# A change to a kernel

A Trainium2 kernel in Tile. Each change is traced through the code before it is run; then its result is given, and at the end why.

## The inputs

From the reference program:

~~~python
D_MODEL = 1024
BATCH = 1
SEQ = 1024
DEPTH = 2
N_A = DEPTH // 2
N_B = DEPTH - N_A
N_VRES = max(N_A - 1, 0)
HEAD_DIM = 64
N_HEADS = D_MODEL // HEAD_DIM
D_FF = 4 * D_MODEL
DECAY_LORA = 64
AAA_LORA = 64
MV_LORA = 32
GATE_LORA = 160
Q_BLOCK = 128
N_MOD = 6
NORM_EPS = 1e-6
GN_EPS = 64e-5
L2_EPS = 1e-12
kernel_name = 'yoco_rwkv7_fox_hybrid'
_drawn_inputs = setup_inputs
def setup_inputs(seed: int = 0) -> dict:
    key = jax.random.key(seed)
    keys = iter(jax.random.split(key, 48))
    f32 = jnp.float32
    def nrm(shape, scale):
        return jax.random.normal(next(keys), shape, f32) * scale
    def unif(shape, lo, hi):
        return jax.random.uniform(next(keys), shape, f32, lo, hi)
    D = D_MODEL
    return {
        'x': nrm((BATCH, SEQ, D), 1.0),
        'c': nrm((BATCH, D), 1.0),
        'mod_w': nrm((DEPTH, D, N_MOD * D), 0.2 * D ** -0.5),
        'mod_b': nrm((DEPTH, N_MOD * D), 0.01),
        'norm_mix_g': 1.0 + nrm((DEPTH, D), 0.02),
        'norm_mlp_g': 1.0 + nrm((DEPTH, D), 0.02),
        'mlp_up': nrm((DEPTH, D, D_FF), D ** -0.5),
        'mlp_down': nrm((DEPTH, D_FF, D), D_FF ** -0.5),
        'rw_mu': unif((N_A, 6, D), 0.0, 1.0),
        'rw_wr': nrm((N_A, D, D), D ** -0.5),
        'rw_wk': nrm((N_A, D, D), D ** -0.5),
        'rw_wv': nrm((N_A, D, D), D ** -0.5),
        'rw_wo': nrm((N_A, D, D), D ** -0.5),
        'rw_w0': unif((N_A, D), -6.0, 0.0),
        'rw_w1': nrm((N_A, D, DECAY_LORA), D ** -0.5),
        'rw_w2': nrm((N_A, DECAY_LORA, D), 0.1 * DECAY_LORA ** -0.5),
        'rw_a0': nrm((N_A, D), 0.1),
        'rw_a1': nrm((N_A, D, AAA_LORA), D ** -0.5),
        'rw_a2': nrm((N_A, AAA_LORA, D), 0.1 * AAA_LORA ** -0.5),
        'rw_g1': nrm((N_A, D, GATE_LORA), D ** -0.5),
        'rw_g2': nrm((N_A, GATE_LORA, D), GATE_LORA ** -0.5),
        'rw_kk': 0.85 + nrm((N_A, D), 0.02),
        'rw_ka': 1.0 + nrm((N_A, D), 0.02),
        'rw_rk': nrm((N_A, N_HEADS, HEAD_DIM), 0.1),
        'rw_lnw': 1.0 + nrm((N_A, D), 0.02),
        'rw_lnb': nrm((N_A, D), 0.01),
        'rw_v0': 1.0 + nrm((N_VRES, D), 0.02),
        'rw_v1': nrm((N_VRES, D, MV_LORA), D ** -0.5),
        'rw_v2': nrm((N_VRES, MV_LORA, D), 0.1 * MV_LORA ** -0.5),
        'kv_norm_g': 1.0 + nrm((D,), 0.02),
        'kv_mod_w': nrm((D, 2 * D), 0.2 * D ** -0.5),
        'kv_mod_b': nrm((2 * D,), 0.01),
        'kv_w': nrm((D, 2 * D + N_HEADS), D ** -0.5),
        'kv_fb': unif((N_HEADS,), 1.0, 5.0),
        'kv_kg': 1.0 + nrm((HEAD_DIM,), 0.02),
        'fx_wqg': nrm((N_B, D, 2 * D), D ** -0.5),
        'fx_qg': 1.0 + nrm((N_B, HEAD_DIM), 0.02),
        'fx_wo': nrm((N_B, D, D), D ** -0.5),
        'final_g': 1.0 + nrm((D,), 0.02),
    }
def setup_inputs(seed=0):
    import zlib
    import numpy as np
    out = dict(_drawn_inputs(seed))
    spreads = {}
    factors = {'norm_mix_g': 2.76,
     'rw_w1': 8.0,
     'rw_w2': 8.0,
     'rw_kk': 4.916,
     'rw_ka': 4.842,
     'rw_lnw': 5.403,
     'rw_lnb': 24.213,
     'kv_norm_g': 8.0,
     'kv_mod_b': 8.0,
     'kv_kg': 8.0,
     'fx_qg': 8.0,
     'final_g': 23.912,
     'norm_mlp_g': 3.259}
    for name, (base, spread) in spreads.items():
        noise = np.random.default_rng([zlib.crc32(name.encode()), seed]).standard_normal(out[name].shape)
        drawn = base * np.exp(spread * noise) if base else spread * noise
        out[name] = __import__('jax').numpy.asarray(drawn.astype(out[name].dtype))
    for name, factor in factors.items():
        out[name] = (out[name] * factor).astype(out[name].dtype)
    return out
~~~

## The kernel

This version passes the check below. Parts that the changes do not touch are left out, as marked.

~~~python
from contextlib import ExitStack
import concourse.bass as bass
import concourse.tile as tile
from concourse import mybir
F32 = mybir.dt.float32
F32R = mybir.dt.float32r
BF16 = mybir.dt.bfloat16
AF = mybir.ActivationFunctionType
ALU = mybir.AluOpType
AX = mybir.AxisListType
PSUM = bass.MemoryType.PSUM
T = 1024
HT = 512
D = 1024
KT = 8
NH = 16
HD = 64
# ... lines 18 to 55 left out
class K:
# ... lines 57 to 59 left out
    def tap(self, name, src):
        if name in self.dbg:
            self.nc.sync.dma_start(out=self.dbg[name], in_=src)
# ... lines 63 to 70 left out
    def bank(self):
        p, tag, n = self.banks[self.nbank % len(self.banks)]
        self.nbank += 1
        return p.tile([128, HT], F32, name=tag, tag=tag, bufs=n)
    def small(self):
        p, tag, n = self.smalls[self.nsmall % len(self.smalls)]
        self.nsmall += 1
        return p.tile([128, HT], F32, name=tag, tag=tag, bufs=n)
    def load_w(self, src, shape=(128, KT, 128)):
# ... lines 80 to 83 left out
        self.w_load = nc.sync.dma_start(out=raw, in_=src)
# ... lines 85 to 87 left out
    def mm3(self, ps, wh, wl, hs, k, first, last):
        mm = self.nc.tensor.matmul
        for p, (_, hh, hl) in zip(ps, hs):
            mm(out=p, lhsT=wh, rhs=hh[k], start=first, stop=False)
        for p, (_, hh, hl) in zip(ps, hs):
            mm(out=p, lhsT=wh, rhs=hl[k], start=False, stop=False)
        for p, (_, hh, hl) in zip(ps, hs):
            mm(out=p, lhsT=wl, rhs=hh[k], start=False, stop=last)
# ... lines 96 to 98 left out
    def beside(self, g, other, n):
        due = 0.0
        while True:
# ... lines 102 to 106 left out
            self.take(other, int(due))
            due -= int(due)
    def take(self, g, n):
        for _ in range(n):
            next(g, None)
    def proj(self, hs, src, mts, evac, lead=1):
        mts = list(mts)
        for g in [mts[:lead]] + [[m] for m in mts[lead:]]:
            w = [self.load_w(src(m)) for m in g]
            ps = [[self.bank() for _ in hs] for _ in g]
# ... lines 117 to 124 left out
    def split(self, out_h, out_l, src, eng=None):
        self.nc.scalar.copy(out=out_h, in_=src)
        (eng or self.nc.vector).tensor_tensor(out=out_l, in0=src, in1=out_h.bitcast(F32), op=ALU.subtract)
    def mod(self, src, n0, bcol, out):
        nc = self.nc
        mp, bufs, n = self.mod_pool
        for c in range(0, D, n):
            acc = mp.tile([128, n], F32, name="modacc", tag="modacc", bufs=2 if bufs > 5 else 1)
            for k in range(KT):
                w = mp.tile([128, n], F32, name="modw", tag="modw", bufs=bufs)
                self.mod_load = nc.sync.dma_start(out=w, in_=src[k * 128:(k + 1) * 128, n0 + c:n0 + c + n])
# ... lines 136 to 141 left out
            ps = self.small()
# ... lines 143 to 152 left out
    def gains(self, g, sc, out):
        self.nc.vector.scalar_tensor_tensor(out=out, in0=sc, scalar=1.0, in1=g, op0=ALU.add, op1=ALU.mult)
# ... lines 155 to 161 left out
    def rms_g(self, x, out, groups=(3, 7)):
        nc = self.nc
        ps = self.small()
# ... lines 165 to 177 left out
    def normed(self, x, rs, A, sh, hh, hl):
        nc = self.nc
        for k in range(KT):
            t = self.t()
            nc.vector.scalar_tensor_tensor(out=t, in0=x[k], scalar=A[:, k:k + 1], in1=rs, op0=ALU.mult, op1=ALU.mult)
            nc.scalar.activation(out=hh[k], in_=t, func=AF.Identity, bias=sh[:, k:k + 1])
            nc.vector.scalar_tensor_tensor(out=hl[k], in0=t, scalar=sh[:, k:k + 1], in1=hh[k].bitcast(F32), op0=ALU.add, op1=ALU.subtract)
    def pool(self, es, name, bufs=1, side="left", space=None):
        kw = dict(space=space) if space else {}
        return es.enter_context(self.tc.tile_pool(name=name, bufs=bufs, side=side, **kw))
    def run(self, stop=99):
        tc, nc, ap = self.tc, self.nc, self.ap
        V, S = nc.vector, nc.scalar
        with ExitStack() as es:
            cp = self.cp = self.pool(es, "const")
# ... lines 193 to 203 left out
            V.tensor_scalar(out=self.blk_m, in0=self.cst("blk"), scalar1=1.0 / HD, scalar2=None, op0=ALU.mult)
# ... lines 205 to 219 left out
            V.tensor_scalar(out=self.qg8, in0=self.col("qg"), scalar1=-HD ** -0.5, scalar2=None, op0=ALU.mult)
            self.md = cp.tile([128, 112], F32, name="md")
            self.A = cp.tile([128, 40], F32, name="A")
            self.G = cp.tile([128, 32], F32, name="G")
            dr = es.enter_context(tc.tile_pool(name="dram", bufs=1, space=bass.MemoryType.DRAM))
# ... lines 225 to 227 left out
            self.Vd = dt("Vd", [T, D])
# ... lines 229 to 233 left out
            self.Ld = dt("Ld", [2 * KT, 128, 8, HD])
            self.T16d = dt("T16d", [2 * KT, 2, 64, 256])
            self.gad = dt("gad", [128, T])
            self.tp = self.pool(es, "tmp", 4)
            self.wp = self.pool(es, "wring", 3)
            self.weng = nc.gpsimd
            pg = self.pool(es, "pg", space=PSUM)
            self.banks, self.nbank = [(pg, "pj", 2)], 0
            self.smalls, self.nsmall = [(pg, "pms", 1)], 0
            er = es.enter_context(ExitStack())
            zp = self.pool(er, "zp")
            self.zt = zp.tile([128, T], F32, name="zt")
            self.sv = zp.tile([128, KT, HD], F32, name="sv")
            self.pe = self.pool(er, "pe", space=PSUM)
            el = es.enter_context(ExitStack())
            rest, done, dense = self.phase_rwkv(el)
            units = self.phase_wkv(er, rest, done)
            e1 = es.enter_context(ExitStack())
            ed = es.enter_context(ExitStack())
            eg = es.enter_context(ExitStack())
            x = [None, None]
            wo = lambda m: ap["wo"][m]
            def beside():
                yield from dense
                el.close()
                self.xq = self.pool(e1, "x0", side="right")
# ... lines 260 to 262 left out
                    yield
                x[0] = self.load_x(self.xq, 0)
                hs = self.gated(0, self.hp)
                yield from self.proj([hs], wo, range(KT), self.residual(x, self.G[:, 0:8]), lead=2)
                yield from self.mlp(x, 0, (0,), self.hp, self.mid)
            m0 = beside()
            units(m0)
            xq, hp, md = self.xq, self.hp, self.mid
            er.close()
            if stop <= 2:
                return
            ex = es.enter_context(ExitStack())
# ... lines 275 to 281 stand in the diff
            hp1 = self.pool(eh, "hp1", 8)
            with ExitStack() as e2:
                self.mod_pool = self.pool(e2, "mp"), 2, D
                hs = self.gated(1, hp1)
                self.take(m0, self.ND[0])
                self.drain(self.proj([hs], wo, range(KT), self.residual(x, self.G[:, 0:8]), lead=2))
                m1 = self.mlp(x, 0, (1,), hp1, md)
                self.take(m1, 2)
                self.take(m0, self.ND[1])
                self.drain(m0)
                self.take(m1, 40)
                def mods():
                    for j in range(6):
                        yield from self.layer_mod(1, j)
                    for j in range(2):
                        yield from self.mod(ap["kvmodw"], j * D, PC["kvmodb"] + j * 8, self.md[:, 96 + j * 8:104 + j * 8])
                self.beside(mods(), m1, self.NMD)
                for o, j in ((16, 2), (24, 5)):
                    V.tensor_scalar(out=self.G[:, o:o + 8], in0=self.mdc(1, j), scalar1=1.0, scalar2=None, op0=ALU.add)
                self.gains(self.col("nmix1", 0, 8), self.mdc(1, 1), self.A[:, 16:24])
# ... lines 302 to 308 stand in the diff
                self.drain(m1)
            eg.close()
            for n in self.dbg:
                self.tap(n, getattr(self, n))
            if self.tap_x(x, stop, 3):
                ed.close()
                return
            ev = self.pool(e3, "evq", 2, side="right")
            def queries():
                yield from self.query(q0, ev)
                q1 = self.norm_half(x, 1, rs[1], self.A[:, 16:24], self.mdc(1, 0), hp)
                yield from self.query(q1, ev)
            q = queries()
            self.phase_kv(x, rs, kv, hp1, q, ev)
            eh.close()
            ex.close()
            if stop <= 4:
                return
            self.phase_fox(q, pg)
            e3.close()
            self.phase_out(x, hp, pg, es)
    def norm_half(self, x, j, rs, A, sh, hp):
        hh = [hp.tile([128, HT], F32R, name="hh", tag="hh") for k in range(KT)]
        hl = [hp.tile([128, HT], F32R, name="hl", tag="hl") for k in range(KT)]
        self.normed(x[j], rs, A, sh, hh, hl)
        return j, hh, hl
    N0 = 17
    NR = 4
# ... lines 337 to 343 stand in the diff
    NMA = 7
    KL = 4
    RP = 0
    MK = 0
# ... lines 348 to 360 stand in the diff
        if stop == at:
            for j in range(2):
                for k in range(KT):
                    self.nc.sync.dma_start(out=self.ap["out"][k][:, j * HT:(j + 1) * HT], in_=x[j][k])
        return stop == at
    def load_x(self, pool, j):
        x = [pool.tile([128, HT], F32, name=f"x{j}{k}") for k in range(KT)]
        for k in range(KT):
            self.nc.sync.dma_start(out=x[k], in_=self.ap["xT"][k][:, j * HT:(j + 1) * HT])
        return x
    def phase_rwkv(self, es):
        tc, nc, ap = self.tc, self.nc, self.ap
        V, S, G = nc.vector, nc.scalar, nc.gpsimd
        hp1 = self.pool(es, "h1", side="right")
        ev = self.pool(es, "ev", 2, side="right")
        xj = self.pool(es, "xj", 8, side="right")
# ... lines 377 to 386 left out
        eh = ExitStack()
# ... lines 388 to 393 left out
        G.memset(self.zt[64:65], 1.0)
        with ExitStack() as ex:
            xp = self.pool(ex, "xin")
            x = [self.load_x(xp, 0), None]
            rs = [xp.tile([128, HT], F32, name=f"rs{j}") for j in range(2)]
            def norm_g(j):
                for k in range(KT):
                    if j == 0:
                        G.memset(h[0][k][:, 0:1], 0.0)
                    else:
                        G.tensor_copy(out=h[1][k][:, 0:1], in_=h[0][k][:, HT:HT + 1])
                    t = self.t()
                    V.scalar_tensor_tensor(out=t, in0=x[j][k], scalar=self.A[:, k:k + 1], in1=rs[j], op0=ALU.mult, op1=ALU.mult)
                    S.activation(out=h[j][k][:, 1:], in_=t, func=AF.Identity, bias=self.mdc(0, 0)[:, k:k + 1])
                    yield
            with ExitStack() as e2:
                self.mod_pool = self.pool(e2, "mp", side="right"), self.NMA, D
                self.rms(x[0], rs[0], range(KT))
# ... lines 412 to 414 left out
            ex.enter_context(tc.issue_after(self.mod_load.ins))
            self.drain(norm_g(0))
            self.mod_pool = self.pool(eh, "mp2", side="right"), self.NMW, D
            def second():
                x[1] = self.load_x(xp, 1)
                yield from self.rms_g(x[1], rs[1])
                yield from norm_g(1)
            k = self.stream(h, 0, 2, xj, ev, al, self.KL)
            self.take(k, self.KA)
            k = self.both(self.lora_wa(h, 0, lw, al), k, 1)
            self.take(k, self.NS0)
            def mods():
                for i in (2, 3, 4, 5):
                    yield from self.layer_mod(0, i)
                V.tensor_scalar(out=self.G[:, 0:8], in0=self.mdc(0, 2), scalar1=1.0, scalar2=None, op0=ALU.add)
                V.tensor_scalar(out=self.G[:, 8:16], in0=self.mdc(0, 5), scalar1=1.0, scalar2=None, op0=ALU.add)
                self.gains(self.col("nmlp0", 0, 8), self.mdc(0, 4), self.A[:, 8:16])
            m = mods()
            if self.MK:
                with tc.issue_after(self.w_load.ins):
                    self.take(m, 2)
            self.beside(second(), k, self.NS)
            for _ in k:
                self.take(m, self.MK)
        r = self.stream(h, 0, 1, xj, ev, al)
        if self.RP:
            with tc.high_priority():
                self.take(r, 1)
            self.take(r, 16)
        else:
            self.take(r, 17)
        v = self.stream(h, 0, 0, xj, ev, al)
        def done():
            self.banks, self.smalls = banks, smalls
            self.take(v, self.N0)
            eh.close()
        def dense():
            yield from v
            yield from self.lora_wa(h, 1, lw, al)
            for i in (1, 2, 0):
                yield from self.stream(h, 1, i, xj, ev, al)
            yield from self.lora_g(h, 1, lw)
        def rest():
            for _ in self.both(self.lora_g(h, 0, lw), r, 3):
                self.take(m, 1)
# ... lines 460 to 462 left out
    def both(self, a, b, n):
        for _ in a:
            yield
            for _ in range(n):
                if next(b, 0) is None:
                    yield
        yield from b
    def lora_wa(self, h, j, lw, al):
        nc, S = self.nc, self.nc.scalar
        s = slice(j * HT, (j + 1) * HT)
        ps = self.bank()
# ... lines 474 to 479 left out
        S.activation(out=self.zt[0:64, s], in_=ps[0:64], func=AF.Tanh)
        S.copy(out=al[:, s], in_=ps[64:128])
    def lora_g(self, h, j, lw):
        nc, S = self.nc, self.nc.scalar
        s = slice(j * HT, (j + 1) * HT)
        ps = [self.bank() for _ in range(2)]
# ... lines 486 to 492 left out
        for a, p in ((g, ps[0]), (self.zt[96:128, s], ps[1][96:128])):
# ... lines 494 to 496 left out
    def stream(self, h, half, which, xj, ev, al, lead=2):
        nc, ap = self.nc, self.ap
        V, S, PE = nc.vector, nc.scalar, nc.tensor
        ident = self.cst("ident")
        j = half
        s = slice(j * HT, (j + 1) * HT)
        def e(n, b=2):
            return ev.tile([128, HT], F32, name=n, tag=n, bufs=b)
        def evac_v(m, j, ps):
# ... lines 506 to 508 left out
            pt = self.small()
            for i in range(4):
                PE.transpose(out=pt[:, i * 128:(i + 1) * 128], in_=v[:, i * 128:(i + 1) * 128], identity=ident)
            ptv = pt.rearrange("p (g c) -> p g c", c=HD)
            mean = ev.tile([128, 8], F32, name="vm", tag="vm")
            V.tensor_reduce(out=mean, in_=ptv, axis=AX.X, op=ALU.add)
            V.tensor_scalar(out=mean, in0=mean, scalar1=1.0 / HD, scalar2=None, op0=ALU.mult)
            vc = e("e1").rearrange("p (g c) -> p g c", c=HD)
            V.tensor_tensor(out=vc, in0=ptv, in1=mean[:, :, None].broadcast_to([128, 8, HD]), op=ALU.subtract)
            nc.sync.dma_start(
                out=self.Vd.rearrange("(a p) d -> p a d", p=128)[:, j * 4:(j + 1) * 4, m * 128:(m + 1) * 128],
# ... lines 520 to 524 left out
        st = []
        def evac_k(m, j, ps):
# ... lines 527 to 529 left out
            pn = self.small()
            PE.matmul(out=pn, lhsT=self.cst("blk"), rhs=kk, start=True, stop=True)
            V.tensor_scalar(out=kk, in0=pn, scalar1=1e-24, scalar2=None, op0=ALU.max)
            st.append((m, kr, kk))
            if len(st) < 2:
                return
            for m, kr, kk in st:
                S.activation(out=kk, in_=kk, func=AF.Ln)
            for m, kr, kk in st:
                S.activation(out=kk, in_=kk, func=AF.Exp, scale=-0.5)
            for m, kr, kk in st:
                a2, at, kp = ev.tile([64, 128], F32, name="a2", tag="a2"), e("e2", 1), e("e3", 1)
                nc.sync.dma_start(out=a2, in_=ap["a2"][m])
                pa = self.small()
                PE.matmul(out=pa, lhsT=a2, rhs=al[:, s], start=True, stop=True)
# ... lines 545 to 549 left out
                for dst, src in ((self.kkd, kk), (self.kpd, kp), (self.bd, at)):
                    nc.sync.dma_start(out=dst[m][:, s], in_=src)
            st.clear()
# ... lines 553 to 561 left out
        yield from self.proj([(j, hh, hl)], lambda m: ap[w][m], range(KT), evac, lead=lead)
    def shift(self, h):
        xx = self.t()
        self.nc.gpsimd.tensor_tensor(out=xx, in0=h[:, 0:HT], in1=h[:, 1:HT + 1], op=ALU.subtract)
        return xx
    def mix(self, h, xx, j, k):
        o = self.t()
        self.nc.vector.scalar_tensor_tensor(out=o, in0=xx, scalar=self.col("mu", j * 8 + k), in1=h[:, 1:HT + 1], op0=ALU.mult, op1=ALU.add)
        return o
    def phase_wkv(self, es, rest, done):
        tc, nc, ap = self.tc, self.nc, self.ap
        V, S, G, PE = nc.vector, nc.scalar, nc.gpsimd, nc.tensor
# ... lines 574 to 585 stand in the diff
        def erl(n, shape, bufs=2):
            return wa.tile(shape, F32, name=n, tag=n, bufs=bufs)
        def bank(n, bufs=1):
            return (self.pe if n == "pe" else pool["p"]).tile([128, 512], F32, name=n, tag=n, bufs=bufs)
        P = erl("P", [128, C, HD + 1], 1)
        V.memset(P[:, :, 0:1], 1.0)
        carry = erl("carry", [128, W], 1)
        V.memset(carry, 1.0)
        V.memset(carry[:, 0:W:HD], 0.0)
        mask = self.cst("mask")[:, None, :]
        c3 = lambda a: a.rearrange("p (c t) -> p c t", t=HD)
        def each(lhs, rhs, rows=64, r0=0, o0=0, n=64, ps=None):
            ps = ps if ps is not None else bank("pl", 2)
            for c in range(C):
                for e in range(2):
                    b, o = e * 64 + r0, e * 64 + o0
                    PE.matmul(out=ps[o:o + rows, c * n:(c + 1) * n], lhsT=lhs(b, c), rhs=rhs(b, c), start=True, stop=True)
                if c == 3 and n == 64:
                    yield
            yield
# ... lines 606 to 624 stand in the diff
            V.tensor_tensor_scan(out=Pi, data0=carry, data1=Pi, initial=0.0, op0=ALU.mult, op1=ALU.add)
            S.activation(out=P[:, :, 1:], in_=c3(Pi), func=AF.Exp, scale=-DECAY)
            S.activation(out=Pi, in_=Pi, func=AF.Exp, scale=DECAY)
            pc = erl("pc", [128, C], 3)
            G.tensor_copy(out=pc, in_=P[:, :, HD])
            V.scalar_tensor_tensor(out=bk[:, :, 0], in0=bk[:, :, 0], scalar=0.5, in1=c3(Pi), op0=ALU.mult, op1=ALU.mult)
            V.scalar_tensor_tensor(out=ar[:, 0], in0=ar[:, 0], scalar=-1.0, in1=P[:, :, 0:64], op0=ALU.mult, op1=ALU.mult)
            lb = erl("lb", [128, C, HD])
            ps = yield from each(lambda b, c: bk[b:b + 64, c, 0], lambda b, c: ar[b:b + 64, 0, c], ps=bank("pe"))
# ... lines 634 to 641 stand in the diff
            lblk = erl("lblk", [64, 16, 16], 1)
            for h in range(2):
                for b in range(4):
                    q, r = (h * 4 + b) * C, h * 64 + b * 16
                    nc.sync.dma_start(out=lblk[q:q + C], in_=self.Ld[u, r:r + 16, :, b * 16:(b + 1) * 16].rearrange("s c t -> c s t"))
            ti, tm = erl("ti", [64, 2, 16, 16], 1), erl("tm", [64, 64], 1)
            tT = ti[:, 1]
            G.memset(tT, 0.0)
            G.memset(tT.rearrange("p a b -> p (a b)")[:, 0:256:17], 1.0)
            for s in range(15):
                n = 15 - s
                t3 = tm[:, :n * (s + 1)].rearrange("p (a b) -> p a b", b=n)
                V.tensor_tensor(out=t3, in0=lblk[:, s:s + 1, s + 1:].broadcast_to([64, s + 1, n]), in1=tT[:, 0:s + 1, s:s + 1].broadcast_to([64, s + 1, n]), op=ALU.mult)
                V.tensor_tensor(out=tT[:, 0:s + 1, s + 1:], in0=tT[:, 0:s + 1, s + 1:], in1=t3, op=ALU.add)
            S.copy(out=ti[:, 0], in_=tT.rearrange("p a b -> p b a"))
            nc.sync.dma_start(out=self.T16d[u].rearrange("i q f -> q i f"), in_=ti.rearrange("p i a b -> p i (a b)"))
            w.update(ar=ar, bk=bk, lb=lb, pc=pc, kr=kr)
        def late(u, w):
            j, p, ts = where(u)
            ar, bk, lb = w["ar"], w["bk"], w["lb"]
            tt, ta = lng("tt", [128, C, HD]), lng("ta", [128, C, 32], 1)
            dn, dT = pool["d"][u % 2]
            for h in range(2):
                for b in range(4):
                    q, r = (h * 4 + b) * C, slice(h * 64 + b * 16, h * 64 + (b + 1) * 16)
# ... lines 667 to 674 stand in the diff
                for c in range(4):
                    for e in range(2):
                        PE.matmul(out=pss[e][:, c * 128:(c + 1) * 128], lhsT=bk[H[e], q * 4 + c].rearrange("p i t -> p (i t)"), rhs=ar[H[e], :, q * 4 + c], start=True, stop=True)
                    if c % 2:
                        yield
                for e in range(2):
                    V.tensor_tensor(out=sc[:, q * 4:(q + 1) * 4, e].rearrange("p c i t -> p c (i t)"), in0=pss[e].rearrange("p (c t) -> p c t", t=128),
                                    in1=mask.broadcast_to([128, 4, 128]), op=ALU.mult)
            ps = bank("pl", 2)
            for c in range(C):
                for e in range(2):
                    PE.matmul(out=ps[H[e], c * HD:(c + 1) * HD], lhsT=sc[64:128, c, e, 0], rhs=uv[64:128, c, e], start=True, stop=True)
                if c % 4 == 3:
                    yield
            xk = sc[:, :, 0, 0]
            S.copy(out=xk, in_=c3(ps))
            x1 = lng("x1", [128, C, HD], 1)
            ps = yield from each(lambda b, c: lb[b:b + 64, c], lambda b, c: dn[b:b + 64, c])
            V.tensor_tensor(out=x1, in0=ps, in1=self.cst("mask16")[:, None, :].broadcast_to([128, C, HD]), op=ALU.mult)
            ps = yield from each(lambda b, c: dT[b:b + 32, c, 0:32], lambda b, c: x1[b:b + 32, c, 0:32], rows=32, n=32)
            for e in range(2):
                r = slice(e * 64, e * 64 + 32)
# ... lines 697 to 703 stand in the diff
                S.copy(out=x2[r], in_=ps[r])
            ps = yield from each(lambda b, c: x2[b:b + 32, c], lambda b, c: tt[b:b + 32, c, 32:64], rows=32, r0=32, n=32)
            for e in range(2):
                r = slice(e * 64, e * 64 + 32)
                S.copy(out=tt[r, :, 32:64], in_=ps[r])
            bv = lng("bv", [128, W], 1)
            nc.sync.dma_start(out=two(bv), in_=pair(self.VTd, p, ts))
            ps = bank("pl", 2)
            PE.matmul(out=ps, lhsT=self.cst("blk"), rhs=w["kr"], start=True, stop=True)
            yield
            V.tensor_tensor(out=bv, in0=ps, in1=bv, op=ALU.mult)
            nc.sync.dma_start(out=pair(self.bvd, p, ts), in_=two(bv))
            bkt = lng("bkt", [128, C, 2, HD])
            for h, copy in ((0, S.copy), (4, V.tensor_copy)):
                ps = bank("pl", 2)
                for c in range(4):
                    PE.transpose(out=ps[:, c * 128:(c + 1) * 128], in_=bk[:, h + c].rearrange("p i t -> p (i t)"), identity=ident)
                yield
                copy(out=bkt[:, h:h + 4].rearrange("p c e d -> p (c e d)"), in_=ps)
            w.update(uv=uv, sc=sc, xk=xk, bkt=bkt, tt=tt)
        def chain(u, w):
# ... lines 725 to 784 stand in the diff
        self.ngated = 0
# ... lines 786 to 792 stand in the diff
            ps = self.small()
            PE.matmul(out=ps, lhsT=self.blk_m, rhs=rs, start=True, stop=True)
            yield
# ... lines 796 to 803 stand in the diff
                V.scalar_tensor_tensor(out=y[:, c], in0=y[:, c], scalar=self.col("lnw", p + q), in1=rs[:, c], op0=ALU.mult, op1=ALU.mult)
                V.scalar_tensor_tensor(out=y[:, c], in0=y[:, c], scalar=self.col("lnb", p + q), in1=bv[:, c], op0=ALU.add, op1=ALU.add)
                PE.matmul(out=ps[:, c], lhsT=g2[:, 0], rhs=ga, start=True, stop=False)
                PE.matmul(out=ps[:, c], lhsT=g2[96:128, 1], rhs=self.zt[96:128, ts], start=False, stop=True)
                yield
            V.tensor_tensor(out=y, in0=y, in1=ps, op=ALU.mult)
            nc.sync.dma_start(out=pair(self.yd, p, ts), in_=two(y))
            self.ngated += 1
        ws = [{} for _ in range(2 * KT)]
        def step(gens):
            for _ in range(self.NR):
                for g in gens:
# ... lines 816 to 819 left out
        def units(beside):
# ... lines 821 to 824 left out
            pool.update(s=self.pool(es, "wkv", 2), p=self.pool(es, "pm", space=PSUM))
            pool["d"] = [(pool["s"].tile([128, C, HD], F32, name=f"dn{i}", bufs=1), pool["s"].tile([128, C, HD], F32, name=f"dT{i}", bufs=1)) for i in range(2)]
            for pr in pool["d"]:
                for d in pr:
                    G.memset(d, 0.0)
            self.beside(late(0, ws[0]), beside, self.NP[2])
            last = iter(())
            for u in range(2 * KT):
# ... lines 833 to 840 left out
                gens = [[pg, self.PR, 0.0], [last, self.NG8 if u == 8 else self.NG, 0.0], [beside, self.NA if u < self.UA else self.NC if u < self.UC else self.NB, 0.0]]
                ch = chain(u, ws[u])
                while True:
                    with tc.high_priority():
                        ins = next(ch, None)
                    if ins is None:
                        break
                    with ExitStack() as ea:
                        for i in ins:
                            if i is not None and self.GATE:
                                ea.enter_context(tc.issue_after(i.ins))
                        step(gens)
                self.drain(pg)
                self.drain(last)
                last = gate(u, ws[u])
            self.drain(last)
# ... lines 857 to 870 left out
    def out_fox(self, x, j, hp):
# ... lines 872 to 878 left out
        yield from self.proj([(j, hh, hl)], lambda m: self.ap["fwo"][m], range(KT), self.residual(x, self.G[:, 16:24]))
    def mlp(self, x, l, js, hp, md):
        nc, ap = self.nc, self.ap
        hs = []
        for j in js:
            rs = md.tile([128, HT], F32, name="mr", tag="mr", bufs=2)
            yield from self.rms_g(x[j], rs)
            hs.append(self.norm_half(x, j, rs, self.A[:, 8 + 16 * l:16 + 16 * l], self.mdc(l, 3), hp))
        gain = self.G[:, 8 + 16 * l:16 + 16 * l]
# ... lines 888 to 896 left out
        def down(c):
            ms = [[(j, [mid[c * 2 + k, j][0] for k in range(2)], [mid[c * 2 + k, j][1] for k in range(2)]) for j in js]][0]
            evac = self.residual(x, gain)
            for q in range(2):
                wh, wl = self.load_w(ap["down"][l][c * 2 + q], (128, 2, 4, 128))
                for i in range(4):
                    ps = [self.bank() for _ in js]
# ... lines 904 to 913 left out
    def evac_norm(self, ev, dst, gain, n):
        nc = self.nc
        V, S, PE = nc.vector, nc.scalar, nc.tensor
        st = []
        def f(m, j, ps):
            sq = ev.tile([128, HT], F32, name="sq", tag="sq", bufs=3)
            S.activation(out=sq, in_=ps, func=AF.Square)
            pn = self.small()
            PE.matmul(out=pn, lhsT=self.blk_m, rhs=sq, start=True, stop=True)
            st.append((m, j, ps, pn, ev.tile([128, HT], F32, name="rn", tag="rn", bufs=3), sq))
            if len(st) < n:
                return
            for m, j, ps, pn, rn, sq in st:
                S.activation(out=rn, in_=pn, func=AF.Ln, bias=self.eps)
            for m, j, ps, pn, rn, sq in st:
                S.activation(out=rn, in_=rn, func=AF.Exp, scale=-0.5)
            for m, j, ps, pn, rn, sq in st:
# ... lines 931 to 934 left out
                for d, src in zip(dst, o):
                    nc.sync.dma_start(out=d[m][:, j * HT:(j + 1) * HT], in_=src.bitcast(F32))
            st.clear()
# ... lines 938 to 949 left out
    def phase_kv(self, x, rs, kv, hp1, q, ev):
        tc, nc, ap = self.tc, self.nc, self.ap
        V, S, PE = nc.vector, nc.scalar, nc.tensor
        ident = self.cst("ident")
        with ExitStack() as es:
            fp = self.pool(es, "fgate", 1)
            self.rms(x[1], rs[1])
            self.take(q, self.NK)
# ... lines 958 to 960 left out
            def evac(m, j, ps):
# ... lines 962 to 966 left out
                pt = self.small()
                for i in range(4):
                    PE.transpose(out=pt[:, i * 128:(i + 1) * 128], in_=v[:, i * 128:(i + 1) * 128], identity=ident)
                pt = pt.rearrange("p (a e d) -> p a e d", e=2, d=HD)
                for e2, n in ((0, "qh"), (1, "ql")):
                    o = er(n).rearrange("p (a i d) -> p a i d", i=2, d=HD)
# ... lines 973 to 975 left out
            hs = [kv, self.norm_half(x, 1, rs[1], self.A[:, 32:40], self.md[:, 96:104], hp1)]
            mts = [m for i in range(KT) for m in (i, KT + i)]
            g = self.proj(hs, lambda m: (ap["wk2"][m] if m < KT else ap["wv2"][m - KT]), mts, evac, lead=self.LK)
            self.take(g, 16 * self.LK + 8)
            wf, wfl = self.load_w(ap["wf"], (128, KT, NH))
            ps = [self.bank() for _ in range(2)]
# ... lines 982 to 991 left out
            self.take(g, 16)
            pt = self.small()
            for i in range(8):
                PE.transpose(out=pt[:, i * NH:(i + 1) * NH], in_=fx[:, i * 128:(i + 1) * 128], identity=ident[0:NH, 0:NH])
# ... lines 996 to 998 left out
            self.take(g, 8)
            pc = self.small()
            PE.matmul(out=pc[:, 0:128], lhsT=self.cst("tri"), rhs=lf2, start=True, stop=True)
            PE.matmul(out=pc[:, 128:256], lhsT=self.cst("ones"), rhs=lf2, start=True, stop=True)
            tot = fp.tile([128, 9, NH], F32, name="tot", tag="tot", bufs=1)
            V.memset(tot[:, 0], 0.0)
            V.tensor_copy(out=tot[:, 1:], in_=pc[:, 128:256].rearrange("p (a h) -> p a h", h=NH))
# ... lines 1006 to 1008 left out
            V.tensor_tensor(out=F, in0=pc[:, 0:128], in1=tot[:, 0:8].rearrange("p a h -> p (a h)"), op=ALU.add)
# ... lines 1010 to 1014 left out
            for i in range(2):
                for j in range(2):
                    self.take(g, 8)
                    fr = er("qh")
                    pt = self.small()
                    for a in range(4):
                        t = j * 4 + a
                        PE.transpose(out=pt[0:NH, a * 128:(a + 1) * 128], in_=nf[:, i, t * NH:(t + 1) * NH], identity=ident)
# ... lines 1023 to 1025 left out
    def phase_fox(self, q, pg):
        with ExitStack() as ea:
            wp = self.pool(ea, "att0", 2)
            psa = self.pool(ea, "psa", 1, space=PSUM)
            self.banks = [(pg, "pj", 2)]
            self.smalls = [(pg, "pms", 1)]
            self.take(q, self.NF0)
            self.beside(self.attend(0, wp, psa), q, self.NQ)
            self.drain(q)
    def phase_out(self, x, hp, pg, es):
        with ExitStack() as em:
            md = self.pool(em, "mid1", 3, side="right")
            def first():
                yield from self.out_fox(x, 0, hp)
                yield from self.mlp(x, 1, (0,), hp, md)
            m0 = first()
            with ExitStack() as ea:
                wp = self.pool(ea, "att1", 2)
                psa = self.pool(ea, "psa1", 1, space=PSUM)
                self.beside(self.attend(1, wp, psa), m0, self.NM)
            px = self.pool(es, "px2", space=PSUM)
            self.banks = [(pg, "pj", 2)] * 2 + [(px, "pk", 4)] * 4
            self.smalls = [(pg, "pms", 1), (px, "pmt", 1)]
            hp1 = self.pool(es, "hp1", 8)
            md1 = self.pool(es, "mid2", 6)
            self.take(m0, self.NF)
            self.drain(self.out_fox(x, 1, hp1))
            m1 = self.mlp(x, 1, (1,), hp1, md1)
            self.take(m1, 2)
            self.drain(m0)
        self.take(m1, 100)
        fin = self.pool(es, "fin", 8)
# ... lines 1058 to 1066 left out
    def attend(self, half, wp, psa):
        tc, nc = self.tc, self.nc
        V, S, G, PE = nc.vector, nc.scalar, nc.gpsimd, nc.tensor
# ... lines 1070 to 1072 left out
        hq = slice(s0, s0 + HT)
        def load(h):
            p, e = divmod(h, 2)
            rows = slice(e * 64, (e + 1) * 64)
# ... lines 1077 to 1081 left out
            G.memset(qa[64:66].bitcast(F32), 1.0)
# ... lines 1083 to 1090 left out
        def scores(ops, t, l, Ps):
# ... lines 1092 to 1094 left out
            q = slice(t * 128, (t + 1) * 128)
# ... lines 1096 to 1100 left out
            for i in range(ns):
                o = psa.tile([128, 512], F32, name="ps", tag="ps", bufs=2)
                ps.append(o)
                PE.matmul(out=o[:, 0:r], lhsT=qs[:, q], rhs=kh[:, i * n:i * n + r], start=True, stop=False)
                PE.matmul(out=o[:, 0:r], lhsT=qa[:, q], rhs=ka[:, i * n:i * n + r], start=False, stop=i < ns - 1)
                if i == ns - 1:
                    PE.matmul(out=o[:, n - 128:n], lhsT=self.identb, rhs=self.maskqk, start=False, stop=True)
# ... lines 1108 to 1111 left out
            if b == 0:
                G.memset(P[:, w:], 0.0)
# ... lines 1114 to 1119 left out
        def values(ops, j, Ps, o, e, then):
# ... lines 1121 to 1123 left out
            def products(k, th, tl):
                for i in range(2):
                    c = slice(i * 256, (i + 1) * 256)
                    PE.matmul(out=po, lhsT=va[:, k + i], rhs=th[:, c], start=k + i == 0, stop=False)
                    PE.matmul(out=po, lhsT=va[:, k + i], rhs=tl[:, c], start=False, stop=k + i == n - 1)
                if k + 2 < n:
                    return
                main, low = slice(e * 64, (e + 1) * 64), slice((1 - e) * 64, (2 - e) * 64)
                s = slice(j * 256, (j + 1) * 256)
# ... lines 1133 to 1136 left out
            for k in range(0, n, 2):
                pt = psa.tile([128, 512], F32, name="pt", tag="pt", bufs=2)
                for i in range(2):
                    for b in range(2):
                        PE.transpose(out=pt[:, i * 256 + b * 128:i * 256 + (b + 1) * 128], in_=Ps[b][:, (k + i) * 128:(k + i + 1) * 128], identity=ident)
# ... lines 1142 to 1148 left out
        def finish(h, l, o):
# ... lines 1150 to 1154 left out
            ps = self.small()
            PE.transpose(out=ps[0:4, 0:128], in_=r1, identity=ident)
# ... lines 1157 to 1164 left out
            for u in range(2):
                nc.sync.dma_start(out=rb[u * 64:(u + 1) * 64], in_=self.rd[h - 1 + u:h + u, hq].broadcast_to([64, HT]))
            G.tensor_tensor(out=rb, in0=rb, in1=g, op=ALU.mult)
            G.tensor_tensor(out=o, in0=o, in1=rb, op=ALU.mult)
# ... lines 1169 to 1171 left out
        for h in range(NH):
# ... lines 1173 to 1177 left out
            for j in range(2):
                Ps = []
                yield from scores(ops, 2 * j, l, Ps)
                if next(prev, 0) is None:
# ... lines 1182 to 1188 left out
    def phase_final(self, x, j, pool):
        nc = self.nc
        rs = self.rs[j]
# ... lines 1192 to 1195 left out
        yield from self.rms_g(x[j], rs, (3, 6, 7))
        for k in [i for p in zip(range(n), range(n, 2 * n)) for i in p] + list(range(2 * n, KT)):
            yield
            if k < n:
                t = y[k]
                nc.gpsimd.tensor_tensor(out=t, in0=t, in1=rs, op=ALU.mult)
            else:
                t = pool.tile([128, HT], F32, name="yf", tag="yf")
                nc.vector.scalar_tensor_tensor(out=t, in0=x[j][k], scalar=self.col("fing", k), in1=rs, op0=ALU.mult, op1=ALU.mult)
            nc.sync.dma_start(out=self.ap["out"][k][:, j * HT:(j + 1) * HT], in_=t)
def layout(inputs):
# ... lines 1207 to 1233 left out
    return {
# ... lines 1235 to 1240 left out
        "w2": split8(np.concatenate([g["rw_w2"][0], g["rw_w0"]], 0)),
# ... lines 1242 to 1264 left out
~~~

## The check

Each version is built for the chip and then run in the instruction-level simulator with its race detector on. The run must end, and the outputs must be finite and agree with the reference within bounds. A version can fail by a data race, a semaphore race, a deadlock, NaN or inf, wrong values, a read of memory that it has not written, or a refusal by the build. The simulator fills memory that was never written with NaN and refuses most reads of bytes that still belong to an earlier tile. Tile gives a tile its slot at its first write; tiles of one tag take their slots in the order in which the code first writes them, while other ready work may be reordered; a deadlock over slots is found when the kernel is built.

## Change 1, to the kernel above

~~~diff
--- before.py
+++ after.py
@@ -275,7 +275,8 @@
             px = self.pool(ex, "px", space=PSUM)
             self.banks = [(pg, "pj", 2)] * 2 + [(px, "pk", 4)] * 4
             self.smalls = [(pg, "pms", 1), (px, "pmt", 1)]
-            x[1] = self.load_x(self.pool(es, "x1"), 1)
+            xq1 = self.pool(es, "x1")
+            x[1] = self.load_x(xq1, 1)
             e3 = es.enter_context(ExitStack())
             hp2 = self.pool(e3, "hp2", 8)
             eh = es.enter_context(ExitStack())
@@ -302,7 +303,7 @@
                 self.gains(self.col("nmlp1", 0, 8), self.mdc(1, 4), self.A[:, 24:32])
                 self.gains(self.col("kvg", 0, 8), self.md[:, 104:112], self.A[:, 32:40])
                 self.take(m1, 100)
-                rs = self.rs = [xq.tile([128, HT], F32, name=f"rs{j}") for j in range(2)]
+                rs = self.rs = [xq1.tile([128, HT], F32, name=f"rs{j}") for j in range(2)]
                 self.rms(x[0], rs[0])
                 kv = self.norm_half(x, 0, rs[0], self.A[:, 32:40], self.md[:, 96:104], hp)
                 q0 = self.norm_half(x, 0, rs[0], self.A[:, 16:24], self.mdc(1, 0), hp2)
@@ -337,7 +338,7 @@
     NMD = 4.5
     SG = 2
     EF = 1
-    NG8 = 0.8
+    NG8 = 1.6
     UA = 7
     UC = 10
     NMW = 5
@@ -348,13 +349,13 @@
     KA = 16
     NS0 = 40
     NS = 1.5
-    NA = 2.2
+    NA = 4.4
     NW = (2, 2)
-    NB = 5.4
-    NC = 3
+    NB = 10.8
+    NC = 6
     NP = (3, 3, 3)
-    PR = 2.2
-    NG = 2
+    PR = 4.6
+    NG = 4
     ND = (20, 40)
     GATE = True
     def tap_x(self, x, stop, at):
@@ -574,12 +575,13 @@
         ident = self.cst("ident")
         H = (slice(0, 64), slice(64, 128))
         C = 8
+        Q, N = 4, 2
         W = C * HD
         def where(u):
-            j, g, q = u // 8, u % 8 // 2, u % 2
-            return j, 2 * g, slice(j * HT + q * 256, j * HT + (q + 1) * 256)
-        two = lambda a: a.rearrange("p (q t) -> p q t", q=2)
-        pair = lambda d, p, ts: d[p:p + 2, :, ts].rearrange("q p t -> p q t")
+            j, g, q = u // 8, u % 8 // 4, u % 4
+            return j, Q * g, slice(j * HT + q * 128, j * HT + (q + 1) * 128)
+        two = lambda a: a.rearrange("p (q t) -> p q t", q=Q)
+        pair = lambda d, p, ts: d[p:p + Q, :, ts].rearrange("q p t -> p q t")
         wa, pool = self.pool(es, "wkva", 2), {}
         def lng(n, shape, bufs=2):
             return pool["s"].tile(shape, F32, name=n, tag=n, bufs=bufs)
@@ -606,19 +608,19 @@
             return ps[:, 0:C * n].rearrange("p (c t) -> p c t", t=n)
         def early(u, w):
             j, p, ts = where(u)
-            w2 = erl("w2", [65, 2, 128], 1)
-            nc.sync.dma_start(out=w2, in_=ap["w2"][p:p + 2].rearrange("q k n -> k q n"))
+            w2 = erl("w2", [65, Q, 128], 1)
+            nc.sync.dma_start(out=w2, in_=ap["w2"][p:p + Q].rearrange("q k n -> k q n"))
             ar = erl("ar", [128, 2, C, HD], 3)
             bk = erl("bk", [128, C, 2, HD])
             nc.sync.dma_start(out=two(ar[:, 0].rearrange("p c t -> p (c t)")), in_=pair(self.kkd, p, ts))
             for i, src in enumerate((self.bd, self.kpd)):
-                for q in range(2):
-                    nc.sync.dma_start(out=bk[:, q * 4:(q + 1) * 4, i], in_=src[p + q, :, ts].rearrange("p (c t) -> p c t", t=HD))
+                for q in range(Q):
+                    nc.sync.dma_start(out=bk[:, q * N:(q + 1) * N, i], in_=src[p + q, :, ts].rearrange("p (c t) -> p c t", t=HD))
             nc.sync.dma_start(out=two(ar[:, 1].rearrange("p c t -> p (c t)")), in_=pair(self.Rd, p, ts))
             Pi = erl("sg", [128, W], self.SG)
             ps = bank("pe")
-            for q in range(2):
-                PE.matmul(out=ps[:, q * 256:(q + 1) * 256], lhsT=w2[:, q], rhs=self.zt[0:65, ts], start=True, stop=True)
+            for q in range(Q):
+                PE.matmul(out=ps[:, q * 128:(q + 1) * 128], lhsT=w2[:, q], rhs=self.zt[0:65, ts], start=True, stop=True)
             yield
             S.activation(out=Pi, in_=ps, func=AF.Tanh, scale=0.5)
             G.tensor_scalar(out=Pi, in0=Pi, scalar1=0.5, scalar2=0.5, op0=ALU.mult, op1=ALU.add)
@@ -634,8 +636,8 @@
             V.tensor_tensor(out=lb, in0=ps, in1=mask[:, :, 0:64].broadcast_to([128, C, HD]), op=ALU.mult)
             nc.sync.dma_start(out=self.Ld[u], in_=lb)
             kr = erl("sg", [128, W], self.SG)
-            for i in range(2):
-                q = slice(i * 4, i * 4 + 4)
+            for i in range(Q):
+                q = slice(i * N, i * N + N)
                 V.scalar_tensor_tensor(out=c3(kr)[:, q], in0=bk[:, q, 1], scalar=self.col("rk", p + i), in1=ar[:, 1, q], op0=ALU.mult, op1=ALU.mult)
             G.tensor_tensor(out=bk[:, :, 1], in0=bk[:, :, 1], in1=c3(Pi), op=ALU.mult)
             G.tensor_tensor(out=ar[:, 1], in0=ar[:, 1], in1=P[:, :, 1:], op=ALU.mult)
@@ -667,8 +669,8 @@
                     for i, d in enumerate((dn, dT)):
                         nc.sync.dma_start(out=d[r, :, b * 16:(b + 1) * 16], in_=self.T16d[u, i, q:q + C].rearrange("c (a b) -> a c b", b=16))
             uv = lng("uv", [128, C, 2, HD])
-            for q in range(2):
-                nc.sync.dma_start(out=uv[64:128, q * 4:(q + 1) * 4], in_=self.Vd[ts, (p + q) * 128:(p + q + 1) * 128].rearrange("(c s) (e d) -> s c e d", s=64, d=HD))
+            for q in range(Q):
+                nc.sync.dma_start(out=uv[64:128, q * N:(q + 1) * N], in_=self.Vd[ts, (p + q) * 128:(p + q + 1) * 128].rearrange("(c s) (e d) -> s c e d", s=64, d=HD))
             sc = lng("sc", [128, C, 2, 2, HD])
             for q in range(2):
                 pss = [bank("pl", 2) for e in range(2)]
@@ -697,7 +699,7 @@
                 V.tensor_tensor(out=ta[r], in0=ps[r], in1=dn[r, :, 0:32], op=ALU.add)
             ps = yield from each(lambda b, c: x1[b:b + 64, c], lambda b, c: dT[b:b + 64, c])
             V.tensor_tensor(out=tt, in0=ps, in1=dT, op=ALU.add)
-            x2 = lng("x2", [128, C, 32], 1)
+            x2 = x1[:, :, 0:32]
             ps = yield from each(lambda b, c: lb[b:b + 32, c, 32:64], lambda b, c: ta[b:b + 32, c], rows=32, o0=32, n=32)
             for e in range(2):
                 r = slice(e * 64 + 32, e * 64 + 64)
@@ -725,60 +727,65 @@
             j, p, ts = where(u)
             ar, uv, sc, xk, bkt, tt, pc = (w[n] for n in ("ar", "uv", "sc", "xk", "bkt", "tt", "pc"))
             yp = bank("py")
-            old = self.sv[:, p:p + 2]
+            old = self.sv[:, p:p + Q]
             begin, end = ts.start == 0, ts.stop == T
-            of = lambda a: a.rearrange("p (q c) d -> p q c d", q=2)
-            pc, xk = pc.rearrange("p (q c) -> p q c", q=2), of(xk)
+            of = lambda a: a.rearrange("p (q c) d -> p q c d", q=Q)
+            pc, xk = pc.rearrange("p (q c) -> p q c", q=Q), of(xk)
             us = [of(uv[0:64, :, e]) for e in range(2)]
             def small(n, bufs=2):
-                return lng(n, [128, 2, HD], bufs)
+                return lng(n, [128, Q, HD], bufs)
             def scaled(st, c):
                 sp = small("sp")
-                G.tensor_tensor(out=sp, in0=st, in1=pc[:, :, c:c + 1].broadcast_to([128, 2, HD]), op=ALU.mult)
+                G.tensor_tensor(out=sp, in0=st, in1=pc[:, :, c:c + 1].broadcast_to([128, Q, HD]), op=ALU.mult)
                 return sp
             def state():
-                return bank("pq")[:, 0:128].rearrange("p (q d) -> p q d", q=2)
+                return bank("pq")[:, 0:Q * HD].rearrange("p (q d) -> p q d", q=Q)
             def both(ps, lhs, rhs, start, stop):
                 for e in range(2):
                     ins = PE.matmul(out=ps[H[e]], lhsT=lhs[H[e]], rhs=rhs[H[e]], start=start, stop=stop)
                 return ins
             st = None if begin else old
             sp = None if begin else scaled(old, 0)
-            for c in range(4):
-                first, last = begin and c == 0, end and c == 3
-                ys = [yp[:, (q * 4 + c) * HD:(q * 4 + c + 1) * HD] for q in range(2)]
+            ins = None
+            for c in range(N):
+                first, last = begin and c == 0, end and c == N - 1
+                ys = [yp[:, (q * N + c) * HD:(q * N + c + 1) * HD] for q in range(Q)]
                 xs = xk[:, :, c]
                 if not first:
                     ps = state()
-                    for q in range(2):
-                        ins = both(ps[:, q], ar[:, 0, q * 4 + c], st[:, q], True, True)
-                    for q in range(2):
-                        both(ys[q], st[:, q], ar[:, 1, q * 4 + c], c + q == 0, False)
+                    with ExitStack() as ea:
+                        if ins is not None:
+                            ea.enter_context(tc.issue_after(ins.ins))
+                        for q in range(Q):
+                            ins = both(ps[:, q], ar[:, 0, q * N + c], st[:, q], True, True)
+                    for q in range(Q):
+                        both(ys[q], st[:, q], ar[:, 1, q * N + c], c + q == 0, False)
                     x = small("xs")
                     ins2 = V.tensor_tensor(out=x, in0=ps, in1=xs, op=ALU.add)
                     xs = x
                     yield ins, ins2
                 ps = state()
-                for q in range(2):
-                    ins = both(ps[:, q], tt[:, q * 4 + c], xs[:, q], True, True)
+                for q in range(Q):
+                    ins = both(ps[:, q], tt[:, q * N + c], xs[:, q], True, True)
                 S.copy(out=us[0][:, :, c], in_=ps[H[0]])
                 yield ins, V.tensor_copy(out=us[1][:, :, c], in_=ps[H[1]])
                 ins2 = None
                 if not last:
                     ps = state()
-                    st = small("st", 3) if c < 3 else old
-                    for q in range(2):
+                    st = small("st", 2) if c < N - 1 else old
+                    for q in range(Q):
                         for e in range(2):
-                            PE.matmul(out=ps[H[e], q], lhsT=bkt[:, q * 4 + c, e], rhs=uv[:, q * 4 + c, e], start=True, stop=True)
+                            ins = PE.matmul(out=ps[H[e], q], lhsT=bkt[:, q * N + c, e], rhs=uv[:, q * N + c, e], start=True, stop=True)
                         if first:
                             ins2 = V.tensor_scalar(out=st[:, q], in0=ps[:, q], scalar1=pc[:, q, c:c + 1], scalar2=None, op0=ALU.mult)
                         else:
                             ins2 = V.scalar_tensor_tensor(out=st[:, q], in0=ps[:, q], scalar=pc[:, q, c:c + 1], in1=sp[:, q], op0=ALU.mult, op1=ALU.add)
-                    if c < 3:
+                    if c < N - 1:
                         sp = scaled(st, c + 1)
-                for q in range(2):
-                    for e in range(2):
-                        ins = PE.matmul(out=ys[q][H[e]], lhsT=uv[:, q * 4 + c, e], rhs=sc[:, q * 4 + c, e, 1], start=first and q == 0, stop=c + q == 4)
+                with tc.issue_after(ins.ins):
+                    for q in range(Q):
+                        for e in range(2):
+                            ins = PE.matmul(out=ys[q][H[e]], lhsT=uv[:, q * N + c, e], rhs=sc[:, q * N + c, e, 1], start=first and q == 0, stop=c == N - 1 and q == Q - 1)
                 yield ins, ins2
             w["y"] = y = lng("y", [128, W], 1)
             S.copy(out=y, in_=yp)
@@ -786,7 +793,7 @@
         def gate(u, w):
             j, p, ts = where(u)
             y, bv, rs = w["y"], self.t(), self.t()
-            ga = lng("ga", [128, 256], 1)
+            ga = lng("ga", [128, 128], 1)
             nc.sync.dma_start(out=ga, in_=self.gad[:, ts])
             nc.sync.dma_start(out=two(bv), in_=pair(self.bvd, p, ts))
             S.activation(out=rs, in_=y, func=AF.Square)
@@ -796,8 +803,8 @@
             S.activation(out=rs, in_=ps, func=AF.Ln, bias=self.gneps)
             S.activation(out=rs, in_=rs, func=AF.Exp, scale=-0.5)
             ps = self.small()
-            for q in range(2):
-                c = slice(q * 256, (q + 1) * 256)
+            for q in range(Q):
+                c = slice(q * 128, (q + 1) * 128)
                 g2 = lng("g2", [128, 2, 128], 1)
                 nc.sync.dma_start(out=g2[:, 0], in_=ap["g2"][p + q][0:128])
                 nc.sync.dma_start(out=g2[96:128, 1], in_=ap["g2"][p + q][128:160])
~~~

### Trace

1. The diff, hunk by hunk.
 - a: names the left pool "x1" `xq1`.
 - b: takes `rs0`, `rs1` from `xq1`, no longer from the right pool `xq`.
 - c, d: rates NG8, NA, NB, NC, PR, NG about doubled. `N0 = 17` and `NP` keep their values.
 - e: `Q, N = 4, 2`; `where` gives 4 row blocks × 128 tokens per unit instead of 2 × 256; `two` and `pair` follow.
 - f: `early`: `w2` becomes [65,4,128]; DMA slices of kkd, bd, kpd, Rd; four matmuls of 128 columns into "pe".
 - g: `kr` loops over 4 blocks.
 - h: `late`: the `uv` loads from `Vd` cover 4 blocks.
 - i: `x2` becomes a view of `x1`.
 - j: `chain`: state tiles [128,4,64], "st" with 2 slots, N trips, `issue_after` around PE groups, a new stop term.
 - k, l: `gate`: `ga` is 128 wide, four column slices.

2. Unit map. u=0: j=0, p=0, tokens 0:128. u=3: p=0, 384:512. u=4: p=4, 0:128. u=8: j=1, p=0, 512:640. u=11: p=0, 896:1024, so `end` is true. u=15: p=4, `end` true. Within one p, time rises through 0..3, then 8..11, so `self.sv[:, p:p + Q]` is carried in order. p reaches 4 and p+Q reaches 8, in range for `sv` with KT=8. All 8 × 1024 cells are covered once.

3. Shapes. A unit has Q*N = 8 = C chunks, block q owning chunks 2q and 2q+1. `bk[:, q*N:(q+1)*N, i]` is [128,2,64] against 128 tokens: equal. `uv[64:128, q*N:(q+1)*N]` is [64,2,2,64] against 128 tokens × 128 channels: equal. The `sc` loop keeps `range(2)` with `q * 4 + c`: it walks groups of four chunks, 0..7, not blocks, so it stays complete. `bkt` likewise uses `h + c` with h in 0, 4.

4. `w2` matmuls: columns 0:128, 128:256, 256:384, 384:512, rhs `zt[0:65, ts]` of 128. The bank is full at 2 KiB. Each is start and stop on its own, and a later start clears bits and not data, as the Trainium skill's PSUM page states. Closed by `start=True, stop=True`.

5. Does `x2` overwrite live `x1`? The `x1` readers are the two `each` calls before `x2`. The write `S.copy(out=x2[r], in_=ps[r])` covers rows 32:64 and 96:128, columns 0:32, and the reader `x2[b:b + 32, c]` has b = 32 or 96. The write comes after both old reads in code order, and the framework orders it after them. No later line reads `x1`. Closed.

6. Chain accumulation in "py". For u=1, c=0, q=0: `both(ys[q], ..., c + q == 0, False)` starts the bank for both 64-row halves; every other one has start false, so clear bits overwrite and set bits add. For u=0, c=0: `start=first and q == 0` fires with e=0 and e=1, one per half; at c=1 `c + q == 0` is false. Stop comes at c=1, q=3, the last group. Closed by `stop=c == N - 1 and q == Q - 1`.

7. Slots and edges. "pq": Q*HD = 256 fp32 = 1 KiB, in one bank. "st": one new tile per unit, since c=1 uses `old`; two slots suffice. At most two each of "sp" and "xs" are used. Can `issue_after` close a cycle? The ys group goes behind the state group, which needs `uv`, `bkt` and a "pq" slot freed by the two copies; none of these need ys. The next ar/st group goes behind ys of the earlier trip, and ys needs no result of that group. When `last` is true, `ins` is the tt matmul, so it is always bound. No `yield` stands inside either block. Closed.

8. Space. wkva: `w2` +1024 B. wkv: sp and xs 2 × 512 to 2 × 1024 each (+2048), st 3 × 512 to 2 × 1024 (+512), `ga` −512, `x2` −1024. Net +2048 B while x0 loses 4096 B. Later "x1" gains the 4096 that x0 lost. While `x0` is open the total does not grow. Likely closed.

9. `gate`: `ga` [128,128] times `g2` into `ps[:, c]`, 128 columns, four disjoint slices, `p + q` up to 7. `y` has one slot, and its write in unit u waits for the reads of gate(u-1), none of which needs the new `y`. Closed.

10. Now who writes what the wider unit reads, starting with `Vd`. Unit 0 used blocks 0 and 1; it now reads `self.Vd[ts, (p + q) * 128:...]` for q = 0..3, so blocks 0, 1, 2, 3. Block m of `Vd` is written by `evac_v(m, ...)` of the generator `v`. Question: have m=2 and m=3 been evacuated in code order by the first step of `late(0, ws[0])`?
 `v` is created in `phase_rwkv` and not advanced there. `done()` does `self.take(v, self.N0)`, 17 steps. The remainder belongs to `dense`: `yield from v`, driven through `beside`.

11. How far do 17 steps go? The inner loop of `proj` is left out. `take(g, 16 * self.LK + 8)` with two halves, and 17 here with one half and lead 2, fit one step per k, per m, per half: 16 steps for m=0,1, the 17th evacuating them. Under a coarser count of 8 steps per group, 17 steps would evacuate m=0,1 and m=2. In neither reading is m=3 written. A count that exhausts `v` in 17 would leave `yield from v` nothing to do.

12. Can the stream beside catch up? In `late`, the `uv` DMAs stand before the first `yield`, so all four reads are traced in the first step of `self.beside(late(0, ws[0]), beside, self.NP[2])`. The loop of `beside` is partly left out, but three steps do not reach m=3: about 33 are needed on the finer count, 24 on the coarser. The start of `units` is left out too; it could advance `beside` further, and no printed change touches it. The printed supply is 17 steps, sized for two blocks.

13. `Rd` has the same shape. `early` reads `pair(self.Rd, p, ts)` = blocks 0..3 before its first `yield`. `r` gets 17 steps in `phase_rwkv` (`self.RP` is 0), and the rest comes from `rest()`. Whether `rest` runs ahead of `early(0)` lies in left-out lines. kkd, kpd and bd come from `k`, which `for _ in k` runs out first; these are safe.

14. Consequence. A DRAM read traced ahead of its write is ordered ahead of it, so the DMA does not wait for `evac_v(3)`; the later write waits for the read. Tokens 0:128 of block 3 are never written at that time, on every schedule. Those bytes are NaN when they are read for `uv[64:128, 6:8]`. Were no read of them refused, `PE.matmul(... lhsT=sc[64:128, c, e, 0], rhs=uv[64:128, c, e])` would put NaN in `xk`, and through the chain in `y`. It is no race, because the dependency orders the pair, and it is no slot error, because `Vd` is one live DRAM tensor.

15. Weighing. Arithmetic, PSUM flags, slots, edges and space close. The fault that stands is the unchanged lead of 17 steps against a first unit that needs four blocks of `Vd`, and probably of `Rd`. It would disappear only if the left-out start of `units` advances `v` well past m=3. The forecast is NaN reaching the computation from DRAM not yet written; a report naming the unwritten read itself is the near alternative.

Verdict before the run: it produces NaN or inf (chance of passing: 24 in 100).

### Result

The version produced NaN or inf.

~~~text
NonfiniteError: Rd_91 has 32768 nan elements, 50%
~~~

## Trying a fix

Step 13 found it: `early(0)` reads four blocks of `Rd` after 17 steps of `r`. The message's 32768 elements are blocks 2 and 3, 2 × 128 × 128 of 65536, hence 50%. Steps 10 to 12 give `Vd` the same short lead, `N0 = 17`.

~~~diff
--- before.py
+++ after.py
@@ -334,5 +334,5 @@
         self.normed(x[j], rs, A, sh, hh, hl)
         return j, hh, hl
-    N0 = 17
+    N0 = 35
     NR = 4
     NMD = 4.5
@@ -445,4 +445,7 @@
         else:
             self.take(r, 17)
+        for _ in range(18):
+            self.take(r, 1)
+            self.take(m, 1)
         v = self.stream(h, 0, 0, xj, ev, al)
         def done():
~~~

Blocks 0 to 3 likely take 33 steps, at most 35 if each group yields once more after evacuation; both leads now reach 35. Taking `m` along keeps its total of steps. No tile grows. The risks are a longer step count in `proj`, and the second half's streams, which unit 8 now also needs four blocks deep, lagging behind the rates. The first lead makes that lag smaller. Chance of passing: 77 in 100.

The patched version passed the check.

The run confirms that four blocks of `Rd` are now written before unit 0 loads them; it was not run on a chip. The patch cures the fault and keeps the four-block units. The count of 35 and the balance of `m` rest on guesses at left-out lines of `proj` and after `self.take(m, 1)`. No run tested `N0 = 35` or the added `m` steps alone. Given up is the overlap of 18 steps of `r` with `rest`, and 18 of `v` with the units.

## Why change 1 failed

The rule that decides comes from the code and the message: a tracked read waits only for writes already issued in code order. Before the change unit 0 read two blocks, which the 17 steps covered; the widened `pair` and the `uv` loop raised the need to four and left both leads alone.

A chip would be harmed too: the load would fetch whatever DRAM held, and `R` feeds `ar[:, 1]` and `kr`. The NaN itself is the simulator's fill.

The trace in hindsight. The forecast was right. Step 13 named the tensor reported, after steps 10 to 12 had built the argument on `Vd`. The result settles its open doubt: `rest()` had not advanced `r` far enough before the load. It also favours the finer count of step 11, since the coarser one would leave one block of four missing, 25%, not 50%.

Steps 11 to 13 rested on left-out lines of `proj`, `beside` and `units`. Step 14's path of NaN through `uv` and `xk` was not observed, because the check reported `Rd`. The `Vd` shortage is a second fault, likely but not shown by the failing run; the patched version lengthens that lead too, with `N0 = 35`, and no run separates the two.

To carry over. When a unit of a software-interleaved kernel is widened over more blocks, recompute every fixed `take` count that must have written those blocks before the first unit's loads are traced, for each tensor read that wide. Check the rates that feed the later units' loads in the same way.
